# A change to a kernel

A Trainium2 kernel in Tile. Each change is traced through the code before it is run; then its result is given, and at the end why.

## The inputs

From the reference program:

~~~python
D_MODEL = 4096
BATCH = 1
SEQ = 256
DEPTH = 1
MIX_WIDTH = D_MODEL
ML_HEADS = 8
ML_DV = MIX_WIDTH // 2 // ML_HEADS
ML_DQK = ML_DV // 2
ML_WIDTH = ML_HEADS * ML_DV
ML_QK_WIDTH = ML_HEADS * ML_DQK
ML_CHUNK = 64
ML_CONV = 4
NSA_HEADS = 16
NSA_HD = (MIX_WIDTH - ML_WIDTH) // NSA_HEADS
NSA_GROUPS = 4
NSA_HPG = NSA_HEADS // NSA_GROUPS
NSA_WIDTH = NSA_HEADS * NSA_HD
NSA_KV_WIDTH = NSA_GROUPS * NSA_HD
CMP_STRIDE = 16
CMP_LEN = 2 * CMP_STRIDE
CMP_HIDDEN = 2 * NSA_HD
SEL_LEN = 64
SEL_TOPK = 16
SEL_QBLOCK = 64
WIN = 512
WIN_QBLOCK = 128
N_BRANCH = 3
REL_BUCKETS = 32
REL_MAX_DIST = 128
PLE_DIM = 256
EPS = 1e-6
NEG_INF = -1e30
FORCE_SCORE = 1e4
IN_SPLITS = (ML_QK_WIDTH, ML_QK_WIDTH, ML_WIDTH, ML_WIDTH, ML_WIDTH, ML_HEADS, ML_HEADS,
             NSA_WIDTH, NSA_KV_WIDTH, NSA_KV_WIDTH, NSA_KV_WIDTH, NSA_KV_WIDTH,
             NSA_KV_WIDTH, NSA_KV_WIDTH, NSA_HEADS * N_BRANCH, NSA_WIDTH)
IN_WIDTH = sum(IN_SPLITS)
_drawn_inputs = setup_inputs
def setup_inputs(seed: int = 0) -> dict:
    key = jax.random.key(seed)
    ks = jax.random.split(key, 20)
    L = DEPTH
    def nrm(k, shape, s):
        return s * jax.random.normal(k, shape, jnp.float32)
    return {
        'x': nrm(ks[0], (BATCH, SEQ, D_MODEL), 1.0),
        'p': nrm(ks[1], (DEPTH, BATCH, SEQ, PLE_DIM), 1.0),
        'norm_w': 1.0 + nrm(ks[2], (L, D_MODEL), 0.05),
        'w_in': nrm(ks[3], (L, D_MODEL, IN_WIDTH), D_MODEL ** -0.5),
        'ml_conv_w': nrm(ks[4], (L, ML_CONV, 2 * ML_QK_WIDTH), ML_CONV ** -0.5),
        'ml_i_bias': nrm(ks[5], (L, ML_HEADS), 0.1),
        'ml_f_bias': 3.0 + nrm(ks[6], (L, ML_HEADS), 0.5),
        'ml_head_norm_w': 1.0 + nrm(ks[7], (L, ML_HEADS, ML_DV), 0.05),
        'nsa_q_norm_w': 1.0 + nrm(ks[8], (L, NSA_HD), 0.05),
        'nsa_k_norm_w': 1.0 + nrm(ks[9], (L, N_BRANCH, NSA_HD), 0.05),
        'cmp_pe_k': nrm(ks[10], (L, CMP_LEN, NSA_HD), 0.1),
        'cmp_pe_v': nrm(ks[11], (L, CMP_LEN, NSA_HD), 0.1),
        'cmp_k_w1': nrm(ks[12], (L, CMP_LEN * NSA_HD, CMP_HIDDEN), (CMP_LEN * NSA_HD) ** -0.5),
        'cmp_k_w2': nrm(ks[13], (L, CMP_HIDDEN, NSA_HD), CMP_HIDDEN ** -0.5),
        'cmp_v_w1': nrm(ks[14], (L, CMP_LEN * NSA_HD, CMP_HIDDEN), (CMP_LEN * NSA_HD) ** -0.5),
        'cmp_v_w2': nrm(ks[15], (L, CMP_HIDDEN, NSA_HD), CMP_HIDDEN ** -0.5),
        'rel_bias': nrm(ks[16], (REL_BUCKETS, NSA_HEADS), 0.5),
        'w_out': nrm(ks[17], (L, MIX_WIDTH, D_MODEL), MIX_WIDTH ** -0.5),
        'ple_proj': nrm(ks[18], (L, PLE_DIM, D_MODEL), PLE_DIM ** -0.5),
        'ple_gate': nrm(ks[19], (L, D_MODEL, D_MODEL), D_MODEL ** -0.5),
    }
def setup_inputs(seed=0):
    import zlib
    import numpy as np
    out = dict(_drawn_inputs(seed))
    spreads = {}
    factors = {'ml_i_bias': 64.0,
     'ml_head_norm_w': 5.669,
     'nsa_q_norm_w': 8.0,
     'nsa_k_norm_w': 8.0,
     'cmp_pe_k': 8.0,
     'cmp_pe_v': 5.381,
     'rel_bias': 6.063}
    for name, (base, spread) in spreads.items():
        noise = np.random.default_rng([zlib.crc32(name.encode()), seed]).standard_normal(out[name].shape)
        drawn = base * np.exp(spread * noise) if base else spread * noise
        out[name] = __import__('jax').numpy.asarray(drawn.astype(out[name].dtype))
    for name, factor in factors.items():
        out[name] = (out[name] * factor).astype(out[name].dtype)
    return out
~~~

## The kernel

This version passes the check below. Parts that the changes do not touch are left out, as marked.

~~~python
from collections import deque
from contextlib import ExitStack
import numpy as np
import concourse.bass as bass
import concourse.tile as tile
from concourse import mybir
from concourse._compat import with_exitstack
from concourse.masks import make_identity
F32 = mybir.dt.float32
F32R = mybir.dt.float32r
AF = mybir.ActivationFunctionType
OP = mybir.AluOpType
AX = mybir.AxisListType
S = 256
D = 4096
EPS = 1e-6
NEG = -1e30
NCMP = 15
HD = 128
COLS = {"kc": 10256, "vc": 10768, "ks": 11280, "vs": 11792, "kw": 12304, "vw": 12816}
COLS.update({f"nq{i}": 8208 + 512 * i for i in range(4)})
COLS.update({f"mq{i}": 512 * i for i in range(2)})
COLS.update({f"mk{i}": 1024 + 512 * i for i in range(2)})
COLS.update({f"mv{i}": 2048 + 512 * i for i in range(4)})
GATES = [("nz", 0), ("nz", 1), ("mz", 0), ("mo", 0), ("mz", 1), ("mo", 1)]
GATE0 = {"nz": 13376, "mz": 6144, "mo": 4096}
EARLY = {-9: ("vs", "vw"), -8: ("mv0", "mv1"), -7: ("ks", "kw"), -10: ("nq1", "nq0")}
ORDER = ["kc", "vc", "small", -9, -8, -7, -10, "nq2", "nq3", "mq0", "mk0", "mq1", "mk1", "mv2", "mv3"]
WIDE = [n for n in ORDER if n != "small" and n not in EARLY]
LOOK = 3
XN = (16, 19, 22, 25)
RAWB = 6
HALVES = slice(0, 256), slice(256, 512)
def cols(m, j):
    return m[:, :, 256 * j:256 * j + 256]
def stream(m, j, c=slice(0, 512)):
    return m[:, :, 256 * j + c.start // 2:256 * j + c.stop // 2].rearrange("p h b -> p b h")
MIXED = (3, 5, 7, 9, 11, 13)
LATE = (7, 9, 11)
MORE = 1
def _plan(head, mixed, between, tail):
    p = [("C", k) for k in head]
    for m, k in zip(mixed, between):
        ms = m if isinstance(m, tuple) else (m,)
        p += [("a", x) for x in ms] + [("C", k)] + [("c", x) for x in ms]
    return p + [("C", k) for k in tail]
PROJ = [("p", 0), ("p", 1)]
FULL = _plan((0,), (3, 5, 7, (9, 11), 13, 1), (2, 4, 6, 8, 10, 12), (14, 15))
SIX = _plan((0, 1), MIXED, (2, 4, 6, 8, 10, 12), (14, 15))
TWICE = (3, (5, 7), 9, 11, (13, 1))
SHIFT = _plan((0,), TWICE, (2, 4, 6, 8, 10), (12, 14, 15))
PLANS = {g: FULL for g in (-5, -4, -3, -2, 1, 2)}
PLANS[-9] = PLANS[-7] = SIX
PLANS[-8] = _plan((0, 1, 2, 3, 4, 5), (7, 9, 11, 13), (6, 8, 10, 12), (14, 15))
CMP_AT = range(2, 12, 3)
PLANS[-10] = _plan((0, 1, 2, 3, 4, 5, 6), (7, 9, (11, 13)), (8, 10, 12), (14, 15))
PLANS[-6] = PLANS[-8]
PLANS[-1] = PLANS[3] = SHIFT
PLANS[0] = _plan((0, 1, 2, 3, 4, 5, 6, 7), (9, 11, 13), (8, 10, 12), (14, 15))
PLANS[4] = PLANS[0][:8] + PROJ + PLANS[0][8:]
PLANS.update({g: _plan((0,), (), (), ()) + PROJ + _plan((2,), TWICE, (4, 6, 8, 10, 12), (14, 15)) for g in (5, 6)})
PLANS[7] = _plan((0,), (), (), ()) + PROJ + _plan((1,), MIXED, (2, 4, 6, 8, 10, 12), (14, 15))
class Acc:
    def __init__(self, n):
        self.n, self.i, self.t = n, 0, None
@with_exitstack
def hymba_block(ctx: ExitStack, tc: tile.TileContext, a, out: bass.AP):
    nc = tc.nc
    MM = nc.tensor.matmul
    cp = ctx.enter_context(tc.tile_pool(name="consts", bufs=1))
    sm_ = ctx.enter_context(tc.tile_pool(name="smalls", bufs=1))
    wk = ctx.enter_context(tc.tile_pool(name="work", bufs=1))
    psp = ctx.enter_context(tc.tile_pool(name="psum", bufs=1, space=bass.MemoryType.PSUM))
    drp = ctx.enter_context(tc.tile_pool(name="dram", bufs=1, space=bass.MemoryType.DRAM))
    ctx.enter_context(tc.manual_schedule())
    def bank(bset, i, shape):
        if bset:
            return side(i, shape)
        return psp.tile(shape, F32, tag=f"mm{i // 2}", name=f"mm{i // 2}", bufs=2)
    def side(i, shape):
        return psp.tile(shape, F32, tag=f"sd{i}", name=f"sd{i}")
    def utile(shape):
        return wk.tile(shape, F32, tag="u", name="u", bufs=3)
    def sqtile(shape):
        return wk.tile(shape, F32, tag="sq", name="sq")
    def stile(shape):
        return wk.tile(shape, F32, tag="s", name="s", bufs=3)
    def pttile(shape):
        return wk.tile(shape, F32, tag="pt", name="pt", bufs=2)
    def small(shape, tag, bufs=2):
        return sm_.tile(shape, F32, tag=tag, name=tag, bufs=bufs)
    tables = deque()
    def const(name, shape):
        t = cp.tile(shape, F32, name=name + "_c")
        tables.append(lambda: nc.sync.dma_start(t, a[name]))
        return t
    pad = sm_.tile([128, 16], F32, name="pad")
    nw = cp.tile([128, 32], F32, name="nw")
# ... lines 99 to 102 left out
    oh = wk.tile([33, 912], F32R, tag="sq", name="oh")
# ... lines 104 to 106 left out
    nc.scalar.activation(pad[:, 0:1], warm[:, 1:2], AF.Copy)
    wps = side(3, [128, 512])
    for n in (512, 512, 128):
        MM(wps[:, 0:n], warm[:, 128:256], warm[:, 0:n], start=True, stop=True)
    idn = cp.tile([128, 128], F32, name="idn")
    make_identity(nc, idn)
    epst = cp.tile([128, 1], F32, name="epst")
# ... lines 114 to 123 left out
    w2 = wk.tile([128, 4, 128], F32, tag="w2", name="w2")
    tables.append(lambda: nc.sync.dma_start(w2, a["w2"]))
    rt = cp.tile([128, 2], F32, name="rt")
    cw = cp.tile([128, 3], F32, name="cw")
    biasc = cp.tile([128, 23, 16], F32, name="biasc")
    nc.gpsimd.memset(biasc[:, 15:23], NEG)
    gi = cp.tile([128, 2, 64], F32, name="gi")
    sg = cp.tile([128, 2, 48], F32, name="sg")
    kct = cp.tile([128, 4, 32], F32, name="kct")
    nc.gpsimd.memset(kct, 0.0)
    hmask = cp.tile([128, 4], F32, name="hmask")
# ... lines 135 to 137 left out
    mrow = cp.tile([8, 256], F32, name="mrow")
    gt = cp.tile([128, 3, 8], F32, name="gt")
    em = cp.tile([128, 2, 8], F32, name="em")
    hss = cp.tile([128, 2, 8], F32, name="hss")
    rr = cp.tile([128, 2, 8], F32, name="rr")
    mrow_d = drp.tile([8, 256], F32, name="mrow_d")
    rext_d = drp.tile([16, 384], F32, name="rext_d")
# ... lines 145 to 147 left out
    def step(queues=None):
        for queue in queues or (urgent, fifo, third):
            if queues is None and queue is fifo and fifo:
                step([third])
            while queue:
                try:
                    next(queue[0])
                    return True
                except StopIteration:
                    queue.popleft()
        return False
    def require(flag):
        n = 0
        while flag not in done:
            n += 1
            assert step() and n < 10000, flag
    def rsqrt(dst, src, n):
        nc.scalar.activation(dst, src, AF.Sqrt, scale=1.0 / n, bias=epst[0:dst.shape[0]])
        nc.vector.reciprocal(dst, dst)
    def scaled(dst, ps, t, eng):
        if eng:
            nc.scalar.activation(dst, ps, AF.Copy, scale=rt[:, t:t + 1])
        else:
            nc.vector.tensor_scalar(dst, ps, rt[:, t:t + 1], None, op0=OP.mult)
# ... lines 172 to 188 left out
    relr = oh[:, 864:896]
    p0 = side(0, [16, 384])
    p1 = side(1, [128, 15, 32])
    def split_rel():
        nc.vector.tensor_copy(relr[:, 0:16], rel33)
        nc.vector.tensor_sub(relr[:, 16:32], rel33, relr[:, 0:16])
    def bias_products():
        for i in range(2):
            MM(p0, relr[:, 16 * i:16 * i + 16], oh[:, 0:384], start=(i == 0), stop=(i == 1))
        for c in range(15):
            i0 = 384 + 128 - 16 * c - 31 + 255
            MM(p1[:, c, :], oh[:, i0:i0 + 128], relr, start=True, stop=True)
    def t_tables():
        rext = stile([16, 384])
        nc.vector.tensor_copy(rext, p0)
        nc.gpsimd.dma_start(rext_d, rext)
        nc.scalar.activation(biasc[:, 0:15], p1[:, :, 0:16], AF.Copy)
        nc.vector.tensor_add(biasc[:, 0:15], p1[:, :, 16:32], biasc[:, 0:15])
        yield
    def evac_u(ps, flag):
        u = utile([128, 2, 512])
        scaled(u[:, 0], ps[0], 0, True)
        scaled(u[:, 1], ps[1], 1, False)
        done.add(flag)
        return u
    def transposed(u, t):
        p = side(t, [128, 4, 128])
        for i in range(4):
            nc.tensor.transpose(p[:, i, :], u[:, t, i * 128:(i + 1) * 128], idn)
        return p
    held = {}
    def t_c(ps, flag, kv):
        u = evac_u(ps, flag)
        yield
        yield
        ct = wk.tile([128, 4, 256], F32, tag="qt", name="ct", bufs=2)
        held[f"c{kv}"] = ct
        pp = [transposed(u, 0), transposed(u, 1)]
        yield
        nc.scalar.activation(ct[:, :, 0:128], pp[0], AF.Copy)
        nc.vector.tensor_copy(ct[:, :, 128:256], pp[1])
        done.add(f"tc{kv}")
        yield
    xq = [None] * 4
    def t_xp():
        for q in range(4):
            if q % 2 == 0:
                held["xq"] = wk.tile([128, 2, 8, 120], F32, tag=f"nat{q // 2}", name="xq")
# ... lines 237 to 246 left out
    def t_move():
        for kp in (3, 5):
            new = mixed_tiles(kp)
            for to, t in zip(new, cb[kp]):
                nc.scalar.activation(to, t, AF.Copy)
                yield
            cb[kp] = new
        done.add("moved")
    def t_small_evac(ps, flag, st):
        nc.vector.tensor_copy(st, ps[0][:, 0:256])
        done.add(flag)
        yield
    def t_small(st):
        while "own-9" not in done:
            yield
        p = side(0, [128, 2, 64])
        for t in range(2):
            MM(p[:, t, :], st[:, t * 128:(t + 1) * 128], fold, start=True, stop=True)
        yield
        for t in range(2):
# ... lines 267 to 269 left out
        yield
        p = side(0, [8, 2, 256])
        for t in range(2):
            for k in range(2):
# ... lines 274 to 303 left out
        yield
        p = side(1, [128, 5, 8])
        for i, src in enumerate((li[:, 0:128], gx, li[:, 128:256], ft[:, 0:128], ft[:, 128:256])):
            nc.tensor.transpose(p[:, i, :], src, idn[0:8, 0:8])
# ... lines 308 to 325 left out
    def t_k(u, br):
        if br == 0:
            for i, n in enumerate(("kh", "kl")):
                held[n] = wk.tile([128, 4, 2, 256], F32R, tag=f"nat{i}", name=n)
        kh, kl = held["kh"], held["kl"]
        yield from normed(u)
        pp = [transposed(u, 0), transposed(u, 1)]
        yield
        c = cw[:, br + 1:br + 2]
        for t in range(2):
            r = slice(t * 128, (t + 1) * 128)
            nc.scalar.activation(kh[:, :, br, r], pp[t], AF.Copy, scale=c)
            nc.vector.scalar_tensor_tensor(kl[:, :, br, r], pp[t], c, kh[:, :, br, r], op0=OP.mult, op1=OP.subtract)
        done.add(f"k{br}")
        yield
    def t_cmp1(ps):
        hs = held["hs"] = pttile([128, 256])
        for kv in range(2):
            r = slice(64 * kv, 64 * kv + 60)
            nc.scalar.activation(hs[r], ps[r], AF.Silu)
        done.add("cmp1")
        yield
    def t_cmp2():
        hs = held["hs"]
        hp = wk.tile([128, 2, 4, 128], F32, tag="qt", name="hp", bufs=2)
        nc.gpsimd.memset(hp, 0.0)
        yield
        pp = [side(2, [128, 2, 60]), side(3, [128, 2, 60])]
        for kv in range(2):
            r = slice(64 * kv, 64 * kv + 60)
            for c in range(2):
                nc.tensor.transpose(pp[kv][:, c, :], hs[r, c * 128:(c + 1) * 128], idn[r, r])
        yield
        hk = stile([128, 2, 60])
        nc.vector.tensor_copy(hk, pp[0])
        for h in range(4):
            for c in range(2):
                nc.vector.tensor_copy(hp[:, c, :, 32 * h:32 * h + NCMP],
                                      pp[1][:, c, :].rearrange("p (g b) -> p g b", b=NCMP))
            if h % 2:
                yield
        pk = side(2, [60, 128])
        pv = side(3, [128, 4, 128])
        for c in range(2):
            MM(pk, hk[:, c, :], w2[:, c, :], start=(c == 0), stop=(c == 1))
        for g in range(4):
            for c in range(2):
                MM(pv[:, g, :], hp[:, c, g, :], w2[:, 2 + c, :], start=(c == 0), stop=(c == 1))
        yield
        ss = small([128, 1], "ss1")
        kn = stile([60, 128])
        nc.scalar.activation(kn, pk, AF.Square, accum_out=ss[0:60])
        vh, vl = held["vcmp"] = [wk.tile([128, 4, 128], F32R, tag=tag, name=n)
# ... lines 379 to 384 left out
        nc.scalar.activation(kn, pk, AF.Copy, scale=ss[0:60, 0:1])
        yield
        p = side(3, [128, 60])
        nc.tensor.transpose(p, kn, idn[0:60, 0:60])
        yield
# ... lines 390 to 393 left out
    def t_evac(ps, flag):
        held[flag] = evac_u(ps, flag)
        unread.append(flag)
        yield
    def t_norm(flag, g):
        while g and f"bd{g - 1}" not in done:
            yield
        yield from normed(held[flag])
        done.add(f"n{flag}")
    def t_nq(flag, g):
        while f"n{flag}" not in done:
            yield
        u = held.pop(flag)
        pp = [transposed(u, 0), transposed(u, 1)]
        unread.remove(flag)
        yield
        qh, ql = (wk.tile([128, 4, 256], F32R, tag="qt", name=n, bufs=2) for n in ("qh", "ql"))
        qt = sqtile([128, 4, 256])
        for t in range(2):
            r = slice(t * 128, (t + 1) * 128)
            nc.scalar.activation(qh[:, :, r], pp[t], AF.Copy)
            nc.vector.tensor_sub(ql[:, :, r], pp[t], qh[:, :, r])
        yield
        nc.scalar.activation(qt[:, :, 0:128], pp[0], AF.Copy)
        nc.vector.tensor_copy(qt[:, :, 128:256], pp[1])
        tb = {}
        def load_tb(h):
            tb[h] = wk.tile([128, 256], F32, tag="tb", name="tb", bufs=4)
            nc.gpsimd.dma_start(tb[h], bass.AP(tensor=rext_d.tensor,
                                               offset=rext_d.offset + (4 * g + h) * 384 + 1,
                                               ap=[[1, 128], [1, 256]]))
# ... lines 425 to 427 left out
        while "cmp" not in done:
            yield
        pt_ = side(1, [128, 256])
        for h in range(4):
            MM(pt_[32 * h:32 * h + 32], kct[:, g, :], qt[:, h, :], start=True, stop=True)
        yield
        ct = stile([128, 256])
        nc.scalar.activation(ct, pt_, AF.Copy)
        yield
        pc = side(2, [128, 2, 4, 32])
        for t in range(2):
            nc.tensor.transpose(pc[:, t].rearrange("p h c -> p (h c)"), ct[:, t * 128:(t + 1) * 128], idn)
        bd = wk.tile([128, 2, 4, 128], F32R, tag="sq", name="bd")
# ... lines 441 to 448 left out
        nc.vector.tensor_reduce(m8, scv, axis=AX.X, op=OP.max)
        nc.vector.tensor_tensor(scv, scv, m8[:, :, None].to_broadcast([128, 8, NCMP]), op=OP.subtract)
        sg4 = sg.rearrange("p t (h b) -> p t h b", b=3)
        def cmp_exp():
            nc.scalar.activation(scv, scv, AF.Exp)
        def cmp_scale():
            sm = small([128, 8], "sm8")
            nc.vector.tensor_reduce(sm, scv, axis=AX.X, op=OP.add)
            nc.vector.reciprocal(sm, sm)
            nc.vector.tensor_tensor(sm.rearrange("p (t h) -> p t h", t=2), sm.rearrange("p (t h) -> p t h", t=2),
                                    sg4[:, :, 4 * g:4 * g + 4, 0], op=OP.mult)
            nc.vector.tensor_tensor(scv, scv, sm[:, :, None].to_broadcast([128, 8, NCMP]), op=OP.mult)
            for t in range(2):
                nc.vector.tensor_tensor(scv[:, 4 * t:4 * t + 4], scv[:, 4 * t:4 * t + 4],
                                        mask01[:, t, None, :].to_broadcast([128, 4, NCMP]), op=OP.mult)
            vh, vl = held["vcmp"]
            for h in range(4):
                nc.scalar.activation(bd[:, 0, h, :], vh[:, g, :], AF.Copy, scale=hmask[:, h:h + 1])
            nc.vector.tensor_tensor(bd[:, 1], vl[:, g, None, :].to_broadcast([128, 4, 128]),
                                    hmask[:, :, None].to_broadcast([128, 4, 128]), op=OP.mult)
        def cmp_trans(pp):
            for t in range(2):
                nc.tensor.transpose(pp[:, t, :], sc[:, 4 * t:4 * t + 4, :].rearrange("p h c -> p (h c)"), idn)
        def cmp_values(pct):
            for t in range(2):
                for i, j in ((0, 0), (1, 0), (0, 1)):
                    MM(o[t].rearrange("p h d -> p (h d)"), pct[:, i, t, :], bd[:, j].rearrange("p h d -> p (h d)"),
                       start=(i, j) == (0, 0), stop=False)
        o = [side(2, [128, 4, 128]), side(3, [128, 4, 128])]
        kh, kl, v = held["kh"], held["kl"], held["v"]
        units = [(h, t) for h in range(4) for t in range(2)]
        sb, mx, sums, ptb, psd = {}, {}, {}, {}, {}
        def scores(i):
            h, t = units[i]
            n = 128 * (t + 1)
            psd[i] = side(0, [128, n, 2])
            r = slice(t * 128, (t + 1) * 128)
            k2, kl2 = (m[:, g, :, 0:n].rearrange("p b s -> p s b") for m in (kh, kl))
            MM(psd[i], qh[:, h, r], k2, start=True, stop=False)
            MM(psd[i], ql[:, h, r], k2, start=False, stop=False)
            MM(psd[i], qh[:, h, r], kl2, start=False, stop=True)
            if t == 0 and h + 2 < 4:
                load_tb(h + 2)
        def bias_max(i):
            h, t = units[i]
            n = 128 * (t + 1)
            sb[i] = stile([128, 2, n])
            bias = tb[h][:, n - 1::-1] if n == 256 else tb[h][:, 127::-1]
            nc.vector.tensor_tensor(sb[i], psd[i].rearrange("p s b -> p b s"), bias[:, None, :].to_broadcast([128, 2, n]), op=OP.add)
            mx[i] = small([128, 2], "mx2", 3)
            nc.vector.tensor_reduce(mx[i], sb[i], axis=AX.X, op=OP.max, negate=True)
        def expo(i):
            sums[i] = small([128, 2], "sm2", 3)
            for b in range(2):
                nc.scalar.activation(sb[i][:, b], sb[i][:, b], AF.Exp, bias=mx[i][:, b:b + 1],
                                     accum_out=sums[i][:, b:b + 1])
        def coef(i):
            h, t = units[i]
            nc.vector.reciprocal(sums[i], sums[i])
            nc.vector.tensor_mul(sums[i], sums[i], sg4[:, t, 4 * g + h, 1:3])
        def scale(i):
            for b in range(2):
                nc.scalar.activation(sb[i][:, b], sb[i][:, b], AF.Copy, scale=sums[i][:, b:b + 1])
        def trans(i):
            h, t = units[i]
            if i:
                psd[i] = side(1, [128, 2, t + 1, 128])
            else:
                tp = side(1, [128, 4, 128])
                psd[0] = tp[:, 0:2].rearrange("p b (s q) -> p b s q", s=1)
                tp = tp[:, 2:4]
                cmp_trans(tp)
                psd["c"] = tp
            for b in range(2):
                for s in range(t + 1):
                    nc.tensor.transpose(psd[i][:, b, s, :], sb[i][:, b, s * 128:(s + 1) * 128], idn)
        def copy_pt(i):
            h, t = units[i]
            ptb[i] = pttile([128, 2, t + 1, 128])
            nc.vector.tensor_copy(ptb[i], psd[i])
        def pv(i):
            h, t = units[i]
            for b in range(2):
                for s in range(t + 1):
                    MM(o[t][:, h, :], ptb[i][:, b, s, :], v[:, s, b, g * 128:(g + 1) * 128],
                       start=False, stop=(i == 6 + t and b == 1 and s == t))
        def at(f, i):
            if 0 <= i < 8:
                f(i)
        for i in range(12):
            at(scores, i)
            if i == 4:
                cmp_values(pct)
            at(trans, i - 3)
            at(pv, i - 4)
            at(bias_max, i)
            if i == 0:
                cmp_exp()
            elif i == 1:
                cmp_scale()
            elif i == 3:
                pct = wk.tile([128, 2, 2, 128], F32R, tag="pt", name="pct", bufs=2)
                nc.scalar.activation(pct[:, 0], psd["c"], AF.Copy)
                nc.vector.tensor_sub(pct[:, 1], psd["c"], pct[:, 0])
            elif i == 4:
                done.add(f"bd{g}")
            at(copy_pt, i - 3)
            at(expo, i)
            if i < 8:
                behind.append(lambda i=i: (coef(i), scale(i)))
            yield
        if g % 2 == 0:
            nat[2 + g // 2] = wk.tile([128, 2, 1024], F32, tag=f"nat{2 + g // 2}", name=f"y{2 + g // 2}")
        y = nat[2 + g // 2]
        for t in range(2):
            nc.scalar.activation(y[:, t, (g % 2) * 512:(g % 2) * 512 + 512], o[t].rearrange("p h d -> p (h d)"), AF.Copy)
        done.add(f"nq{g}")
        yield
    def t_mqk(flag, k, j):
        u = held.pop(flag)
        pp = [transposed(u, 0), transposed(u, 1)]
        unread.remove(flag)
        c = utile([128, 4, 264])
        nc.gpsimd.memset(c[:, :, 0:3], 0.0)
        yield
        nc.scalar.activation(c[:, :, 3:131], pp[0], AF.Copy)
        nc.vector.tensor_copy(c[:, :, 131:259], pp[1])
        yield
        acc = sqtile([128, 4, 256])
# ... lines 578 to 584 left out
        r = wk.tile([128, 4, 256], F32, tag="qt", name="mqk", bufs=2)
# ... lines 586 to 588 left out
    def new_mv(i):
        mv = wk.tile([128, 2080], F32, tag="ab"[i], name="mv")
        held[f"mv{i}"] = mv[:, 0:2056].rearrange("p (t h d) -> p t h d", t=2, h=4)
        nc.gpsimd.memset(held[f"mv{i}"][:, :, :, 256:257], 1.0)
    def t_mv(ps, flag, j):
        if j == 2:
            new_mv(1)
        for t in range(2):
            scaled(held["mv1"][:, t, 2 * (j % 2):2 * (j % 2) + 2, 0:256],
                   ps[t].rearrange("p (h d) -> p h d", d=256), t, t == 0)
        done.add(flag)
        yield
    def t_mlstm(j):
# ... lines 602 to 605 left out
        def load_m(hl):
            mbs[hl] = wk.tile([128, 2, 128], F32, tag="tb", name="mb", bufs=4)
            nc.gpsimd.dma_start(mbs[hl], bass.AP(tensor=mrow_d.tensor, offset=mrow_d.offset + (4 * j + hl) * 256,
                                                 ap=[[0, 128], [1, 256]]))
        for hl in range(2):
            load_m(hl)
        y = nat[j] = wk.tile([128, 2, 1024], F32, tag=f"nat{j}", name=f"y{j}")
        yield
        st = [{} for _ in range(4)]
        def scores(hl):
            ps = st[hl]["ps"] = side(hl % 2, [128, 3, 128])
            MM(ps[:, 0:2, :].rearrange("p a b -> p (a b)"), k[:, hl, 0:128], q[:, hl, :], start=True, stop=True)
            MM(ps[:, 2, :], k[:, hl, 128:256], q[:, hl, 128:256], start=True, stop=True)
        def decay(hl):
            h, mb = 4 * j + hl, mbs.pop(hl)
            if hl + 2 < 4:
                load_m(hl + 2)
            w = st[hl]["w"] = stile([128, 3, 128])
            tm = st[hl]["tm"] = stile([128, 2, 128])
            nc.vector.tensor_tensor(tm, mb, future[:, None, :].to_broadcast([128, 2, 128]), op=OP.add)
            nc.scalar.activation(w[:, 1], mb[:, 1], AF.Exp, bias=gt[:, 1, h:h + 1], scale=-1.0)
        def decay2(hl):
            h, w, tm = 4 * j + hl, st[hl]["w"], st[hl]["tm"]
            nc.scalar.activation(w[:, 0], tm[:, 0], AF.Exp, bias=gt[:, 0, h:h + 1], scale=-1.0)
            nc.scalar.activation(w[:, 2], tm[:, 1], AF.Exp, bias=gt[:, 2, h:h + 1], scale=-1.0)
        def weigh(hl):
            sc = st[hl]["sc"] = pttile([128, 3, 128])
            nc.vector.scalar_tensor_tensor(sc, st[hl]["ps"], 128 ** -0.5, st[hl]["w"], op0=OP.mult, op1=OP.mult)
        def values(hl):
            sc = st[hl]["sc"]
            n = st[hl]["n"] = [side(2, [128, 257]), side(3, [128, 257])]
            MM(n[0], sc[:, 0], v[:, 0, hl, :], start=True, stop=True)
            MM(n[1], sc[:, 1], v[:, 0, hl, :], start=True, stop=False)
            MM(n[1], sc[:, 2], v[:, 1, hl, :], start=False, stop=True)
        def normal(hl):
            h, n = 4 * j + hl, st[hl]["n"]
# ... lines 642 to 666 left out
    def new_stat(c):
        sh[c] = wk.tile([128, 4, 256], F32R, tag=f"sh{c}", name=f"sh{c}")
        sl[c] = wk.tile([128, 4, 256], F32R, tag=f"sl{c}", name=f"sl{c}")
    cb = {}
    def mixed_tiles(kp, tag="b"):
        if tag == "e":
            if kp in (3, 7, 11):
                held["cb"] = wk.tile([128, 2, 2, 4, 128], F32R, tag={3: "a", 7: "nat2", 11: "nat3"}[kp], name="cb")
            t = held["cb"][:, int(kp in (5, 9, 13))]
            return t[:, 0], t[:, 1]
        if tag == "t":
            return [[wk.tile([128, 2, 128], F32R, tag="tb", name="cb", bufs=4) for _ in range(2)] for _ in range(2)]
        if kp == MORE:
            t = wk.tile([128, 2, 4, 128], F32R, tag="a" if tag == "b" else "b", name="cb")
        elif kp in (3, 5):
            t = wk.tile([128, 2, 4, 128], F32R, tag="qt", name="cb", bufs=2)
        elif kp == 7:
            t = wk.tile([128, 2, 4, 128], F32R, tag="sq", name="cb")
        elif kp == 13:
            return [wk.tile([128, 4, 128], F32R, tag="pt", name="cb", bufs=2) for _ in range(2)]
        else:
            if kp == 9:
                held["cb"] = wk.tile([128, 2, 2, 4, 128], F32R, tag=tag, name="cb")
            t = held["cb"][:, int(kp == 11)]
        return t[:, 0], t[:, 1]
    def runs(t, v):
        return [(t[i], v[:, 2 * i:2 * i + 2]) for i in range(2)] if isinstance(t, list) else [(t, v)]
# ... lines 694 to 714 left out
    def t_late():
        while "ml0" not in done:
            yield
        yield from t_mix(LATE[1:], "x", "a")
    def t_stat(chunks, weighted, bset=1, pace=2, pause=0):
        def chunk(c, col0, gate, flag):
            src, o = nat[col0 // 1024], col0 % 1024
            scales = col0 // 128 in weighted
            pp = [bank(bset, 2 * (c % 2) + half, [128, 2, 256]) for half in range(2)]
            for i in range(4):
                for t in range(2):
                    k = o + i * 128
                    nc.tensor.transpose(pp[i // 2][:, i % 2, t * 128:(t + 1) * 128], src[:, t, k:k + 128], idn)
            yield
            new_stat(c)
            f = {}
            for half in range(2):
                p, hs = pp[half], slice(2 * half, 2 * half + 2)
                w = [hnw[:, col0 // 128 + 2 * half + i:col0 // 128 + 2 * half + i + 1] for i in range(2)] if scales else None
                if 2 * c + half in MIXED or flag in (f"y{MORE // 2}", f"r{MORE // 2}") and half == MORE % 2:
# ... lines 735 to 749 left out
            for half in range(2):
                p, hs = pp[half], slice(2 * half, 2 * half + 2)
                if scales and half in f:
                    nc.vector.tensor_sub(sl[c][:, hs].rearrange("p k t -> p (k t)"),
                                         f[half].rearrange("p a t -> p (a t)"),
                                         sh[c][:, hs].rearrange("p k t -> p (k t)"))
                elif scales:
                    for i in range(2):
                        k = col0 // 128 + 2 * half + i
# ... lines 759 to 782 left out
        under_way, waiting = deque(), deque(chunks)
# ... lines 784 to 796 left out
    def gemm_unit(src, mm, pre=None, post=None, kind="wide"):
        units.append(dict(src=src, mm=mm, pre=pre, post=post, kind=kind))
    ngroup = [0]
    evq = []
    def wide_group(name, w, stat_flag, post, marks=None):
# ... lines 802 to 806 left out
        def start():
            if prev:
                require(prev)
            box["ps"] = [psp.tile([128, 512], F32, tag=tag or f"mm{t}", name=tag or f"mm{t}", bufs=2) for t in range(2)]
        for u in range(16):
            def mm(hi, lo, u=u):
                for j in range(2):
                    c, k = divmod(2 * u + j, 4)
                    first, last = (u == 0 and j == 0), (u == 15 and j == 1)
                    for s, m, st in ((sh, hi, first), (sl, hi, False)):
                        for t in range(2):
                            MM(box["ps"][t], s[c][:, k, t * 128:(t + 1) * 128], stream(m, j), start=st, stop=False)
                    for t in range(2):
                        MM(box["ps"][t], sh[c][:, k, t * 128:(t + 1) * 128], stream(lo, j), start=False, stop=last)
            def pre(u=u):
                if u == 0:
                    start()
                if stat_flag and u % 2 == 0:
                    require(f"{stat_flag}{u // 2}")
            def fin(u=u):
                if marks and u % 2:
                    done.add(f"{marks}{u // 2}")
                if u == 15:
                    post(box["ps"], flag)
            gemm_unit(w[u], mm, pre, fin)
    def add(*gens):
        fifo.extend(gens)
    xraw = {}
    def split_x(k):
        c, kk = divmod(k, 4)
        if kk == 0:
            new_stat(c)
        x = xraw[c][:, kk]
        nc.scalar.activation(sh[c][:, kk], x, AF.Copy, scale=nw[:, k:k + 1])
        nc.vector.scalar_tensor_tensor(sl[c][:, kk], x, nw[:, k:k + 1], sh[c][:, kk],
                                       op0=OP.mult, op1=OP.subtract)
    def evac(ps, flag):
        while len(unread) > 1:
            assert step()
        urgent.append(t_evac(ps, flag))
    def p1_post(name):
        kind, i = name[:2], name[2:]
        i = int(i) if i.isdigit() else 0
        def post(ps, flag):
            if name == "kc":
                add(t_c(ps, flag, 0))
                urgent.append(t_mix((3, 5), "e", "e"))
            elif name == "vc":
                add(t_c(ps, flag, 1), t_xp())
            elif kind == "nq":
                evac(ps, flag)
                third.append(t_norm(flag, i))
                add(t_nq(flag, i))
            elif kind in ("mq", "mk"):
                evac(ps, flag)
                add(t_mqk(flag, int(kind == "mk"), i))
                if name == "mk0":
                    add(t_mlstm(0))
                if name == "mk1":
                    third.append(t_late())
                    add(t_mix(LATE[:1], "x"), t_mlstm(1))
            elif kind == "mv":
                if i == 2:
                    require("nq3")
# ... lines 871 to 874 left out
    def small_group():
        flag = "ev_small"
        box = {}
        def post():
            st = pttile([128, 256])
            urgent.append(t_small_evac(box["ps"], flag, st))
            add(t_small(st), t_move())
        prev = evq[-2]
        evq.append(flag)
        def pre():
            require(prev)
            box["ps"] = [psp.tile([128, 512], F32, tag=f"mm{t}", name=f"mm{t}", bufs=2) for t in range(2)]
        for u in range(4):
            def mm(hi, lo, u=u):
                for j in range(8):
                    c, k = divmod(8 * u + j, 4)
                    MM(box["ps"][0][:, 0:256], hi[:, j], sh[c][:, k], start=(u == 0 and j == 0), stop=False)
                    MM(box["ps"][0][:, 0:256], hi[:, j], sl[c][:, k], start=False, stop=(u == 3 and j == 7))
            gemm_unit(a["w_small"][u], mm, pre if u == 0 else None,
                      post if u == 3 else None, kind="narrow")
    cbox = {}
    def cmp_unit(u):
        def pre():
            if u == 0:
                require("own-9")
                cbox["ps"] = side(3, [128, 256])
            if u % 4 == 0:
                require(f"xq{u // 4}")
        def mm(raw, _):
            o = cbox["ps"]
            for j in range(2):
                l = 2 * u + j
                for kv in range(2):
                    MM(o[64 * kv:64 * kv + 60], xq[l // 8][:, l % 8, 60 * kv:60 * kv + 60],
                       raw[:, j, 256 * kv:256 * kv + 256], start=(l == 0), stop=(l == 31))
        gemm_unit(a["w1"][u], mm, pre, (lambda: urgent.append(t_cmp1(cbox["ps"]))) if u == 15 else None, kind="raw")
    def t_p():
        pr = utile([128, 2, 256])
        nc.sync.dma_start(pr, a["p"])
        yield
        ph, pl = (wk.tile([128, 2, 256], F32R, tag=tag, name=n) for n, tag in (("ph", "w2"), ("pl", "vcmp")))
        nc.scalar.activation(ph, pr, AF.Copy)
        nc.vector.tensor_sub(pl, pr, ph)
        held["ph"], held["pl"] = ph, pl
        done.add("p")
        yield
    def load_x(g, t):
        if t == 0:
            nat[g] = wk.tile([128, 2, 1024], F32, tag=f"nat{g}", name=f"x1_{g}")
        nc.sync.dma_start(nat[g][:, t], a["x"][t * 128:(t + 1) * 128, g * 1024:(g + 1) * 1024])
# ... lines 925 to 942 left out
    def t_x1_own(g, own):
        while f"mix{g}" not in done:
            yield
        for j in range(2):
            for t in range(2):
                c = nat[g][:, t, 512 - 512 * j:1024 - 512 * j]
                nc.vector.tensor_add(c, own[t][j].t, c)
        done.add(f"own{g}")
        yield
# ... lines 952 to 1024 left out
    def t_early_own(g, own, us):
# ... lines 1026 to 1032 left out
        if g == -9:
            held["v"] = wk.tile([128, 2, 2, 512], F32, tag="b", name="vsw")
        elif g == -8:
            new_mv(0)
        for j in range(2):
            for t in range(2):
                if g == -9:
                    scaled(held["v"][:, t, 1 - j], us[j][:, t], t, t == 0)
                elif g == -8:
                    scaled(held["mv0"][:, t, 2 - 2 * j:4 - 2 * j, 0:256],
                           us[j][:, t].rearrange("p (h d) -> p h d", d=256), t, t == 0)
# ... lines 1044 to 1046 left out
        if g == -7:
            add(t_k(us[1], 0), t_k(us[0], 1))
            third.append(t_cmp2())
        elif g == -10:
            for i in range(2):
                flag = f"ev_nq{i}"
# ... lines 1053 to 1056 left out
    def emit(seq):
        for acc, s, m in seq:
            MM(acc.t, s, m, start=acc.i == 0, stop=acc.i == acc.n - 1)
            acc.i += 1
    def pair_group(g, w, stat):
        plan = PLANS[g]
        bset = g % 2
        nC, nM = (sum(1 for kind, _ in plan if kind == x) for x in "Ca")
        own = [[Acc(6 * nC + (0 if (t, j) == (1, 0) else 3 * nM)) for j in range(2)] for t in range(2)]
        oth = [Acc(3 * nM) for _ in range(4)]
        us, pj, raw, left, tail = [], {}, {}, {c: 2 for c in range(8)}, []
        def start():
            if g == -9:
                require("tc1")
            elif g == -10:
                require("oth-7")
            elif g == -6:
                require("ev_mv2")
                require("ev_mv3")
# ... lines 1076 to 1081 left out
        def start_oth():
            for flag in {-9: ("ev_kc", "ev_vc", "ev_small"), -8: ("own-9", "small", "cmp1"), -7: ("own-8", "moved"), -10: ("own-7", "k1", "cmp"),
                         -6: ("ml1",)}.get(g, (f"own{g - 1}",)):
                require(flag)
            require(f"{stat}7")
            if g >= 4:
                require(f"pj{g}")
            for i in range(4):
                oth[i].t = bank(1 - bset, i, [128, 512])
        def blocks(kp):
            c, b = kp // 2, 2 * (kp % 2)
            return lambda k, t: (sh[c][:, b + k, t * 128:(t + 1) * 128], sl[c][:, b + k, t * 128:(t + 1) * 128])
        def product(acc, st, hi, lo):
            return [(acc, st[0], hi), (acc, st[1], hi), (acc, st[0], lo)]
        def both(*products):
            emit([p for ps in zip(*products) for p in ps])
        def mixed(kp, i):
            return [t[i // 2][:, i % 2] if isinstance(t, list) else t[:, i] for t in cb[kp]]
        def new_activations(g, chunks, b):
            if g < 0:
                add(t_stat([(c, (c * 512 + 2048) % 4096, f"p1_{c}", f"y{c}") for c in chunks], range(16), b, 1 + b, 2 - 2 * b))
            else:
                add(t_stat([(c, c * 512, f"p2_{c}", f"r{c}") for c in chunks], (), b, 1 + b, 2 - 2 * b))
        def finish(kp):
            if g in (-1, 3):
                left[kp // 2] -= 1
                if not left[kp // 2]:
                    done.add(f"p{1 + (g == 3)}_{kp // 2}")
        first, first_a = [True], [True]
        def unit(src, split, mm, kp=None, opens=False, post=None):
            def pre():
                if first[0]:
                    start()
                    first[0] = False
                if kp is not None:
                    require(f"{stat}{kp // 2}" + ("m" if opens else ""))
                if opens and first_a[0]:
                    start_oth()
                    first_a[0] = False
            units.append(dict(src=src, mm=mm, pre=pre, post=post, kind="pair", split=split))
        def sums(kp, k):
            r0, r = raw[kp]
            if k == 0:
                nc.vector.tensor_add(cols(r0, 1), cols(r0, 1), cols(r0, 0))
            elif k == 1:
                nc.vector.tensor_add(cols(r0, 0), cols(r0, 0), cols(r, 0))
            else:
                nc.vector.tensor_add(cols(r, 0), cols(r, 0), cols(r0, 1))
                nc.vector.tensor_add(cols(r, 1), cols(r, 1), cols(r, 0))
        opened = deque()
        def split_and_sum(r, kp=None):
            low = split_all(r)
            def rest():
                hl = low()
                if opened and opened[0][0] != kp:
                    sums(*opened.popleft())
                return hl
            return rest
# ... lines 1140 to 1161 left out
            def post():
                if k:
                    finish(kp)
            unit(w[kp, k], split, mm, kp, post=post)
        def a_units(kp):
            def split1(r):
                raw[kp] = [r]
                return split_one(r)
            def split2(r):
                raw[kp].append(r)
                low = split_all(r, keep=True)
                def rest():
                    hl = low()
                    sums(kp, 0)
                    opened.extend(((kp, 1), (kp, 2)))
                    return hl
                return rest
            def mm1(hi, lo):
                emit(product(oth[0], blocks(kp)(0, 0), stream(hi, 0), stream(lo, 0)))
            def mm2(hi, lo):
                both(product(own[0][0], mixed(kp, 2), stream(hi, 0), stream(lo, 0)),
                     product(own[0][1], blocks(kp)(1, 0), stream(hi, 1), stream(lo, 1)))
# ... lines 1184 to 1186 left out
            def mm1(hi, lo):
                both(product(oth[3], mixed(kp, 1), stream(hi, 0), stream(lo, 0)),
                     product(oth[1], mixed(kp, 3), stream(hi, 1), stream(lo, 1)))
            def mm2(hi, lo):
                both(product(oth[2], mixed(kp, 0), stream(hi, 0), stream(lo, 0)),
                     product(own[1][1], blocks(kp)(1, 1), stream(hi, 1), stream(lo, 1)))
            def post():
                finish(kp)
                if last:
                    urgent.append(t_x1_oth(g, oth) if 0 <= g < 4 else t_out_oth(g, oth, us))
                    if g in (-1, 3):
                        new_activations(g, range(2), 0)
            unit(None, lambda _: split_and_sum(raw[kp][0], kp), mm1)
            unit(None, lambda _: split_and_sum(raw[kp][1], kp), mm2, post=post)
        def p_unit(j):
            box = {}
            def pre():
                require("p")
                require(f"own{g - 1}")
                if g == 4:
                    require("r7")
                box["ps"] = [bank(1 - bset, 2 * j + t, [128, 512]) for t in range(2)]
            def mm(hi, lo):
                ps, ph, pl = box["ps"], held["ph"], held["pl"]
                for t in range(2):
                    tk = slice(t * 128, (t + 1) * 128)
                    for k in range(2):
                        MM(ps[t], ph[:, k, tk], stream(hi, k), start=(k == 0), stop=False)
                        MM(ps[t], pl[:, k, tk], stream(hi, k), start=False, stop=False)
                        MM(ps[t], ph[:, k, tk], stream(lo, k), start=False, stop=(k == 1))
            def t_pj():
                if j == 0:
                    pj[0] = wk.tile([128, 2, 2, 512], F32, tag="a", name="pj")
                for t in range(2):
                    nc.scalar.activation(pj[0][:, j, t], box["ps"][t], AF.Copy)
                if j == 1:
                    done.add(f"pj{g}")
                yield
# ... lines 1225 to 1243 left out
                def late(t=t, after=after):
                    if after:
                        after()
                    require("y5" if g == 0 else "y7")
                    load_x(g, t)
# ... lines 1249 to 1272 left out
        elif name in EARLY:
# ... lines 1274 to 1287 left out
    def load(n):
# ... lines 1289 to 1293 left out
        raws[n] = wk.tile([128, 8, 64] if units[n]["kind"] == "narrow" else [128, 2, 512], F32, tag="raw", name="raw", bufs=RAWB)
# ... lines 1295 to 1299 left out
        if n in XN:
            j = XN.index(n)
            nat[j] = wk.tile([128, 2, 1024], F32, tag=f"nat{j}", name=f"xn{j}")
# ... lines 1303 to 1306 left out
    def split_tiles():
        return (wk.tile([128, 2, 512], F32R, tag="whi", name="whi", bufs=LOOK + 1),
                wk.tile([128, 2, 512], F32R, tag="wlo", name="wlo", bufs=LOOK + 1))
    def split_all(r, keep=False):
        hi, lo = split_tiles()
        nc.scalar.activation(hi, r, AF.Copy)
        def low():
            nc.vector.tensor_sub(lo, r, hi)
            held_raw[0] -= not keep
            return hi, lo
        return low
    def split_one(r):
        hi, lo = split_tiles()
        nc.scalar.activation(cols(hi, 0), cols(r, 1), AF.Copy)
        def low():
            nc.vector.tensor_sub(cols(lo, 0), cols(r, 1), cols(hi, 0))
            return hi, lo
        return low
    lows = {}
    def split_high(n):
# ... lines 1327 to 1332 left out
        elif kind == "narrow":
            hl = wk.tile([128, 8, 128], F32R, tag="whi", name="whl", bufs=LOOK + 1)
            nc.scalar.activation(hl[:, :, 0:64], r, AF.Copy)
            def low():
                nc.vector.tensor_sub(hl[:, :, 64:128], r, hl[:, :, 0:64])
                held_raw[0] -= 1
                return hl, None
# ... lines 1340 to 1363 left out
    N = len(units)
    loads = deque(n for n in range(N) if units[n]["src"] is not None)
    def load_some():
        while loads and held_raw[0] < RAWB:
            held_raw[0] += 1
            load(loads.popleft())
# ... lines 1370 to 1401 left out
def _bucket(dist):
    n = np.maximum(dist, 0)
    nf = np.maximum(n, 1).astype(np.float32)
    large = 16 + (np.log(nf / np.float32(16)) / np.float32(np.log(8.0)) * np.float32(16)).astype(np.int32)
    return np.where(n < 16, n, np.minimum(large, 31))
def _onehot():
    d = np.concatenate([np.arange(384) - 128, np.arange(480) - 255])
    o = np.zeros((33, d.size), np.float32)
    o[np.where(d < 0, 32, _bucket(d)), np.arange(d.size)] = 1.0
    return o
def _blocks(w, cols):
    k = w.shape[0]
    o = np.empty((len(cols), k // 256, 128, 2, 512), w.dtype)
    for g, c in enumerate(cols):
        b = w[:, c:c + 512]
        o[g] = b.reshape(k // 256, 2, 128, 256, 2).transpose(0, 2, 4, 1, 3).reshape(k // 256, 128, 2, 512)
    return o
def _pairs(w):
    v = w.reshape(16, 2, 128, -1, 2, 256, 2)[:, :, :, :, ::-1].transpose(3, 0, 1, 2, 6, 4, 5)
    return np.ascontiguousarray(v).reshape(-1, 16, 2, 128, 2, 512)
# ... lines 1422 to 1459 left out
def kernel(**inputs):
    import concourse.bacc as _bacc
    from concourse.bass_utils import run_bass_kernel_spmd as _run
    arrays = _layout({n: np.asarray(v) for n, v in inputs.items()})
    nc = _bacc.Bacc("TRN2", target_bir_lowering=False, num_devices=1, dynamic_dma_scratch_size=4096)
    args = {n: nc.dram_tensor(f"in_{n}", v.shape, mybir.dt.from_np(v.dtype), kind="ExternalInput").ap()
            for n, v in arrays.items()}
    out = nc.dram_tensor("out_x", (S, D), F32, kind="ExternalOutput").ap()
    with tile.TileContext(nc) as tc:
        hymba_block(tc, args, out)
    r = _run(nc, [{f"in_{n}": v for n, v in arrays.items()}], core_ids=[0])
    return r.results[0]["out_x"].reshape(1, S, D)
~~~

## The check

Each version is built for the chip and then run in the instruction-level simulator with its race detector on. The run must end, and the outputs must be finite and agree with the reference within bounds. A version can fail by a data race, a semaphore race, a deadlock, NaN or inf, wrong values, a read of memory that it has not written, or a refusal by the build. The simulator fills memory that was never written with NaN and refuses most reads of bytes that still belong to an earlier tile. Tile gives a tile its slot at its first write; tiles of one tag take their slots in the order in which the code first writes them, while other ready work may be reordered; a deadlock over slots is found when the kernel is built.

## Change 1, to the kernel above

~~~diff
--- before.py
+++ after.py
@@ -53,7 +53,7 @@
 PLANS[-9] = PLANS[-7] = SIX
 PLANS[-8] = _plan((0, 1, 2, 3, 4, 5), (7, 9, 11, 13), (6, 8, 10, 12), (14, 15))
 CMP_AT = range(2, 12, 3)
-PLANS[-10] = _plan((0, 1, 2, 3, 4, 5, 6), (7, 9, (11, 13)), (8, 10, 12), (14, 15))
+PLANS[-10] = _plan((0, 1, 2, 3, 4, 5, 6, 8), (7, 9, (11, 13)), (10, 12, 14), (15,))
 PLANS[-6] = PLANS[-8]
 PLANS[-1] = PLANS[3] = SHIFT
 PLANS[0] = _plan((0, 1, 2, 3, 4, 5, 6, 7), (9, 11, 13), (8, 10, 12), (14, 15))
@@ -461,18 +461,20 @@
             for t in range(2):
                 nc.vector.tensor_tensor(scv[:, 4 * t:4 * t + 4], scv[:, 4 * t:4 * t + 4],
                                         mask01[:, t, None, :].to_broadcast([128, 4, NCMP]), op=OP.mult)
+        def cmp_spread():
             vh, vl = held["vcmp"]
             for h in range(4):
                 nc.scalar.activation(bd[:, 0, h, :], vh[:, g, :], AF.Copy, scale=hmask[:, h:h + 1])
             nc.vector.tensor_tensor(bd[:, 1], vl[:, g, None, :].to_broadcast([128, 4, 128]),
                                     hmask[:, :, None].to_broadcast([128, 4, 128]), op=OP.mult)
-        def cmp_trans(pp):
+        def cmp_trans():
+            pp = psd["c"] = side(1, [128, 2, 128])
             for t in range(2):
                 nc.tensor.transpose(pp[:, t, :], sc[:, 4 * t:4 * t + 4, :].rearrange("p h c -> p (h c)"), idn)
         def cmp_values(pct):
             for t in range(2):
                 for i, j in ((0, 0), (1, 0), (0, 1)):
-                    MM(o[t].rearrange("p h d -> p (h d)"), pct[:, i, t, :], bd[:, j].rearrange("p h d -> p (h d)"),
+                    MM(o[t].rearrange("p h d -> p (h d)"), pct[i][:, t, :], bd[:, j].rearrange("p h d -> p (h d)"),
                        start=(i, j) == (0, 0), stop=False)
         o = [side(2, [128, 4, 128]), side(3, [128, 4, 128])]
         kh, kl, v = held["kh"], held["kl"], held["v"]
@@ -511,14 +513,7 @@
                 nc.scalar.activation(sb[i][:, b], sb[i][:, b], AF.Copy, scale=sums[i][:, b:b + 1])
         def trans(i):
             h, t = units[i]
-            if i:
-                psd[i] = side(1, [128, 2, t + 1, 128])
-            else:
-                tp = side(1, [128, 4, 128])
-                psd[0] = tp[:, 0:2].rearrange("p b (s q) -> p b s q", s=1)
-                tp = tp[:, 2:4]
-                cmp_trans(tp)
-                psd["c"] = tp
+            psd[i] = side(1, [128, 2, t + 1, 128])
             for b in range(2):
                 for s in range(t + 1):
                     nc.tensor.transpose(psd[i][:, b, s, :], sb[i][:, b, s * 128:(s + 1) * 128], idn)
@@ -537,7 +532,9 @@
                 f(i)
         for i in range(12):
             at(scores, i)
-            if i == 4:
+            if i == 2:
+                cmp_trans()
+            elif i == 4:
                 cmp_values(pct)
             at(trans, i - 3)
             at(pv, i - 4)
@@ -546,10 +543,12 @@
                 cmp_exp()
             elif i == 1:
                 cmp_scale()
-            elif i == 3:
-                pct = wk.tile([128, 2, 2, 128], F32R, tag="pt", name="pct", bufs=2)
-                nc.scalar.activation(pct[:, 0], psd["c"], AF.Copy)
-                nc.vector.tensor_sub(pct[:, 1], psd["c"], pct[:, 0])
+            elif i == 2:
+                pct = [sm_.tile([128, 2, 128], F32R, tag="pct", name="pct", bufs=1),
+                       wk.tile([128, 2, 128], F32R, tag="tb", name="pcl", bufs=4)]
+                nc.scalar.activation(pct[0], psd["c"], AF.Copy)
+                nc.vector.tensor_sub(pct[1], psd["c"], pct[0])
+                cmp_spread()
             elif i == 4:
                 done.add(f"bd{g}")
             at(copy_pt, i - 3)
~~~

### Trace

1. The diff, hunk by hunk.
 - `PLANS[-10]`: head becomes 0..6 and 8, the between list (10, 12, 14), the tail (15,). It touches unit order only.
 - `cmp_scale` is cut in two. The `bd` writes (tag "sq") move to `cmp_spread`.
 - `cmp_trans` takes its own `side(1, [128, 2, 128])`, tag sd1, and sets `psd["c"]`.
 - `cmp_values` indexes `pct[i][:, t, :]`.
 - `trans(0)` loses its special case and takes `[128, 2, 1, 128]` on sd1.
 - The loop runs `cmp_trans` at trip 2.
 - `pct` becomes two 1024-byte tiles: one in `sm_` (tag "pct", bufs 1) and one on tag "tb" (bufs 4). Both are written at trip 2, followed by `cmp_spread`. Tag "pt" loses `pct`.

2. Is the new plan complete? The C blocks are 0-6, 8, 10, 12, 14, 15 (twelve) and the mixed ones are 7, 9, 11, 13 (four). All sixteen appear once. The old plan was also twelve and four, so `Acc(6 * nC + ...)` and `Acc(3 * nM)` count to the same stops. The opening order is a7 C10 c7, a9 C12 c9, a11 a13 C14 c11 c13, C15.

3. Are the weight sums made in time? After a11 and a13, `opened` holds (11,1), (11,2), (13,1), (13,2), since `sums(kp, 0)` runs at once. C14 should have two units, because `finish` follows `if k:`; `c_unit` itself is partly left out. If each goes through `split_and_sum`, it pops one entry, giving (11,1) and (11,2). Then c11's first unit sees `opened[0][0]` = 13, not 11, and pops (13,1); its second pops (13,2). c13 follows with its sums made. This is the shape of the old C12 trip, with 14 in place of 12. Raw tiles held at once are likewise unchanged: four for 11 and 13, plus the C block's.

4. Does a later opening or shorter tail block anything? `start_oth` for -10 requires "own-7", "k1" and "cmp". It now comes one C block later, so those flags have more time. Block 8 needs chunk 4 of the stat flag, and the later mixed blocks need theirs as before. After c13 only the two units of C15 remain, so `t_out_oth` has fewer units in which to run. It sits on `urgent`, served first and in order, and `require` steps until a flag appears. The lines of `t_early_own` that add the nq generators are partly left out. What is printed shows a shift in time, with no order turned round.

5. The sd1 rotation. Before the loop, `pt_` is on sd1 and is read by the copy into `ct`. The loop's `scores` uses sd0; `o` holds sd2 and sd3. At trip 2, `cmp_trans` writes sd1 after the `ct` copy. Its readers are the ACT copy and the vector subtract of the same trip. At trip 3, `trans(0)` takes sd1 and must wait for both readers, which precede it in the code and need nothing from it. `copy_pt(0)` reads it in the same trip, then `trans(1)` at trip 4, and `trans(7)` at trip 10. Can `psd` keys collide? `scores(i)` sets `psd[i]`, `bias_max(i)` reads it in the same trip, and `trans(i)` overwrites it three trips later. "c" is a separate key. No collision.

6. Is `sc` final at trip 2? `cmp_exp` is issued at trip 0 and `cmp_scale`, up to the mask multiply, at trip 1; both are direct calls, not put on `behind`. The transposes at trip 2 come after them in code, so Tile records the read after the write. PE waits for the vector engine there. The vector work of trips 0 and 1 needs only scores already issued on PE, so no cycle forms.

7. `bd` on "sq", one buffer. The earlier holder `qt` is read by the `pt_` products, before the loop. `bd` is now first written at trip 2 instead of 1. Could another "sq" user write between? `t_norm` of the next group waits for `bd{g}`, still set at trip 4, after `cmp_values` was issued. `t_mqk` comes later on the same `fifo`, whose head alone advances. `cmp_values` at trip 4 reads both halves of `bd`, which `cmp_spread` filled at trip 2: four ACT copies for index 0, one vector multiply for index 1. The name `vh, vl` moves with the code. This holds.

8. `pct` values. Index 0 is the F32R-rounded copy of `psd["c"]`; index 1 is `psd["c"]` minus it. The products (0,0), (1,0), (0,1) read `pct[0]`, `pct[1]`, `pct[0]`, the same pairing as `pct[:, i]` before. The subtract has one PSUM input and one SBUF input, which respects the Trainium skill's PSUM page: at most one tensor input of a VectorE instruction from PSUM. Both tiles are F32R like `bd`. The write at trip 2 precedes the use at trip 4.

9. The "tb" ring is the place most likely to deadlock. The lines that load h = 0 and 1 are left out; `if t == 0 and h + 2 < 4` loads h = 2 at trip 0 and h = 3 at trip 2, which implies two earlier. First writes for g = 0 are tb0, tb1, tb2, tb3 (trip 2, inside `scores(2)`, before `pcl`), then `pcl`. The fifth must wait for tb0. Its readers are `bias_max(0)` and `bias_max(1)`, issued at trips 0 and 1, already ahead on the same vector queue. So `pcl` gets a slot.
 For g = 1, the four tb loads replace g=0's tb1 (last read `bias_max(3)`), tb2 (`bias_max(5)`), tb3 (`bias_max(7)`) and `pcl` (last read in `cmp_values`, trip 4 of g = 0). All are issued before group 1 starts. Then `pcl` of group 1 replaces its own tb0, as above. The ring closes for every group, whatever the rotation.
 Later users are the `mb` loads and the four-tile "t" blocks, which need slots whose readers are finished by then. Where `mixed_tiles` is asked for "t" is left out; four such tiles fill the ring, so they could not already have lived beside `load_tb`. Size: [128, 256] and [128, 2, 128] are both 1024 bytes.

10. The single "pct" buffer in `sm_`. Group g+1 writes it at its trip 2, after group g's `cmp_values`. No cycle.

11. Tag "pt" now serves only `copy_pt` here: `ptb[i]` at trip i+3, read by `pv(i)` at trip i+4. Two slots suffice, with more room than before.

12. Tag "s" (three slots): `sb[0..2]` fill it by trip 2, and `bias_max(3)` comes after `trans(0)` in trip 3. This is unchanged. If `sc` lies on it (the line is left out), its last reader has only moved earlier.

13. Space. The growth is 1024 bytes in `sm_`. Summing the visible work tags per partition: u 12672, sq 4096, s 6144, pt 4096, w2 2048, vcmp 2048, qt 8192, tb 4096, nat 32768, a and b 16640, sh and sl 65536, raw 24576, whi and wlo 32768. That is 215680. With 224 KiB active and a 4096-byte scratch, 225280 remain, leaving about 9600 for `consts` and `smalls`. Printed constants take about 5000; others are left out. The total cannot be formed, and a margin of a few KiB is plausible but unproven.

14. Weighing. No printed line gives a race, a stale read or a wrong pairing. The riskiest new access is `pcl` as fifth tile on "tb"; it is closed by `at(bias_max, i)` reading tb0 for the last time at trip 1. What stays open is 1 KiB of SBUF against an unformed total; a refusal for space would be the first failure if there is one. The forecast is a pass.

Verdict before the run: it passes the check (chance of passing: 82 in 100).

### Result

The version passed the check. It also gave the right result on a Trainium2 chip.

## Why change 1 passed

A near version deadlocked:

~~~text
DeadlockException: Deadlock detected!
Tile raw_4310 (needed by I-4311, InstDMACopy from kernel.py::1297) is waiting for a slot of tag 'raw' (without tag= or offset=, a tile's tag is its name) of pool 'work' (bufs=6); all of that tag's slots are held by raw_4110, raw_4133, raw_4153, raw_4177, raw_4220, raw_4260.
Tile sd1_4333 (needed by I-4334, InstMatmult from kernel.py::519) is waiting for a slot of tag 'sd1' (without tag= or offset=, a tile's tag is its name) of pool 'psum' (bufs=1); all of that tag's slots are held by sd1_4286.
[cut]
~~~

From that version to this one:

~~~diff
--- before.py
+++ after.py
@@ -545,5 +545,6 @@
                 cmp_scale()
             elif i == 2:
-                pct = [wk.tile([128, 2, 128], F32R, tag="tb", name="pct", bufs=4) for _ in range(2)]
+                pct = [sm_.tile([128, 2, 128], F32R, tag="pct", name="pct", bufs=1),
+                       wk.tile([128, 2, 128], F32R, tag="tb", name="pcl", bufs=4)]
                 nc.scalar.activation(pct[0], psd["c"], AF.Copy)
                 nc.vector.tensor_sub(pct[1], psd["c"], pct[0])
~~~

The place that could break is the "tb" ring of four. By trip 2 of group 0 the printed lines have `tb[0]` to `tb[3]` first written (the loads of 0 and 1 lie on left-out lines, but `bias_max` needs them). `units` gives head 0 to `bias_max(0)` and `bias_max(1)`, head 1 to `bias_max(2)` and `bias_max(3)`. The fifth tile, `pcl`, takes the slot of `tb[0]`; its last reader was issued at trip 1, ahead of `nc.vector.tensor_sub(pct[1], psd["c"], pct[0])`.

The near version put both halves on "tb". The second half then needed the slot of `tb[1]`, whose last reader, `bias_max(3)`, comes at trip 3 behind that same subtract on the in-order vector queue. The subtract waits for a reader queued behind it. That reader cannot be moved ahead either: `bias_max(3)` writes `sb[3]`, a fourth tile on the three slots of "s", and `sb[0]` is freed only after `trans(0)`, which needs the sd1 slot. It also reads `psd["c"]`, so that tile is not released: the message shows `sd1_4333`, needed by a matmul, blocked by `sd1_4286`. By the diff's line numbers, line 519 is the transpose in `trans`, so this is likely `trans(0)` blocked by the tile of `cmp_trans`; the "tb" entry is likely in the cut part, and the `raw` wait a consequence.

The "pct" tag in `sm_` takes one half off the ring. The rule is the slot rule stated with the check plus the code's order.

The trace in hindsight. Step 9 decided it: it placed `pcl` fifth on "tb" and closed the wait with `bias_max(0)` and `bias_max(1)`, issued at trips 0 and 1. It did not say that a sixth tile would have failed; the near run shows that. Steps 5 and 10 closed the sd1 tile and the single "pct" buffer. The sum in step 13 recounts to 215680 bytes, leaving 9600; the result settles its open doubt, since the build found space. Steps 3, 4, 9, 12 and 13 leaned partly on left-out lines (`c_unit`, `t_early_own`, the first `load_tb` calls, where `sc` lies, the other constants); the pass settles them for this version.

To carry over. When a change adds tiles to a shared ring in mid-loop, count the first writes in code order and check that the last reader of each displaced tile is neither queued behind the new writer on the same in-order queue nor waiting for work that is; here one extra tile fits and two deadlock.
